# A change to a kernel

A Trainium2 kernel in Tile. Each change is traced through the code before it is run; then its result is given, and at the end why.

## The inputs

From the reference program:

~~~python
D_MODEL = 1024
BATCH = 1
SEQ = 1024
DEPTH = 2
MEM_LEN = 256
EPS = 1e-6
GLA_HEADS = 4
GLA_DV = 96
GLA_DK = 48
GLA_QK = GLA_HEADS * GLA_DK
GLA_WIDTH = GLA_HEADS * GLA_DV
GLA_GATE_RANK = 16
GLA_TAU = 16.0
GLA_CHUNK = 64
CONV_WIDTH = 256
CONV_K = 3
MLA_HEADS = 6
MLA_NOPE = 64
MLA_ROPE = 32
MLA_V = 64
MLA_Q_RANK = 256
MLA_KV_RANK = 256
MLA_WIDTH = MLA_HEADS * MLA_V
ROPE_BASE = 10000.0
Q_BLOCK = 128
D_MIX = GLA_WIDTH + CONV_WIDTH + MLA_WIDTH
MEM_HEADS = 4
MEM_HEAD_DIM = 128
MEM_INNER = MEM_HEADS * MEM_HEAD_DIM
IN_SPLITS = (GLA_QK, GLA_QK, GLA_WIDTH, GLA_GATE_RANK, GLA_WIDTH,
             CONV_WIDTH, CONV_WIDTH, CONV_WIDTH, CONV_WIDTH,
             MLA_Q_RANK, MLA_KV_RANK, MLA_ROPE, MLA_WIDTH)
IN_WIDTH = sum(IN_SPLITS)
kernel_name = 'hybrid_gla_shortconv_mla_memory_trunk'
_drawn_inputs = setup_inputs
def setup_inputs(seed: int = 0) -> dict:
    key = jax.random.key(seed)
    ks = jax.random.split(key, 24)
    f32 = jnp.float32
    def dense(k, fan_in, fan_out):
        return jax.random.normal(k, (DEPTH, fan_in, fan_out), f32) * (fan_in ** -0.5)
    def gain(k, n):
        return 1.0 + 0.02 * jax.random.normal(k, (DEPTH, n), f32)
    x = jax.random.normal(ks[0], (BATCH, SEQ, D_MODEL), f32)
    mem = jax.random.normal(ks[1], (BATCH, MEM_LEN, D_MODEL), f32)
    offset = jax.random.randint(ks[2], (BATCH, 1), 0, 1024, dtype=jnp.int32)
    positions = jnp.arange(SEQ, dtype=jnp.int32)[None, :] + offset
    return {
        'x': x,
        'mem': mem,
        'positions': positions,
        'norm_mix': gain(ks[3], D_MODEL),
        'w_in': dense(ks[4], D_MODEL, IN_WIDTH),
        'gla_w_gate': dense(ks[5], GLA_GATE_RANK, GLA_QK),
        'gla_b_gate': 0.02 * jax.random.normal(ks[6], (DEPTH, GLA_QK), f32),
        'gla_norm': gain(ks[7], GLA_DV),
        'conv_w': jax.random.normal(ks[8], (DEPTH, CONV_K, CONV_WIDTH), f32) * (CONV_K ** -0.5),
        'mla_q_norm': gain(ks[9], MLA_Q_RANK),
        'mla_w_uq': dense(ks[10], MLA_Q_RANK, MLA_HEADS * (MLA_NOPE + MLA_ROPE)),
        'mla_kv_norm': gain(ks[11], MLA_KV_RANK),
        'mla_w_ukv': dense(ks[12], MLA_KV_RANK, MLA_HEADS * (MLA_NOPE + MLA_V)),
        'w_out': dense(ks[13], D_MIX, D_MODEL),
        'norm_xattn': gain(ks[14], D_MODEL),
        'norm_mem': gain(ks[15], D_MODEL),
        'mem_wq': dense(ks[16], D_MODEL, MEM_INNER),
        'mem_wk': dense(ks[17], D_MODEL, MEM_INNER),
        'mem_wv': dense(ks[18], D_MODEL, MEM_INNER),
        'mem_wo': dense(ks[19], MEM_INNER, D_MODEL),
        'norm_final': 1.0 + 0.02 * jax.random.normal(ks[20], (D_MODEL,), f32),
    }
def setup_inputs(seed=0):
    import zlib
    import numpy as np
    out = dict(_drawn_inputs(seed))
    spreads = {}
    factors = {'gla_b_gate': 8.0,
     'gla_norm': 5.538,
     'mla_q_norm': 8.0,
     'mla_kv_norm': 8.0,
     'norm_xattn': 8.0,
     'norm_mem': 8.0,
     'norm_final': 2.95}
    for name, (base, spread) in spreads.items():
        noise = np.random.default_rng([zlib.crc32(name.encode()), seed]).standard_normal(out[name].shape)
        drawn = base * np.exp(spread * noise) if base else spread * noise
        out[name] = __import__('jax').numpy.asarray(drawn.astype(out[name].dtype))
    for name, factor in factors.items():
        out[name] = (out[name] * factor).astype(out[name].dtype)
    return out
~~~

## The kernel

This version passes the check below. Parts that the changes do not touch are left out, as marked.

~~~python
import math
from contextlib import ExitStack
import numpy as np
import concourse.bass as bass
import concourse.tile as tile
from concourse import mybir
from concourse._compat import with_exitstack
F32 = mybir.dt.float32
F32R = mybir.dt.float32r
I32 = mybir.dt.int32
U32 = mybir.dt.uint32
AF = mybir.ActivationFunctionType
ALU = mybir.AluOpType
AX = mybir.AxisListType
P = 128
D = 1024
S = 1024
NT = S // P
KT = D // P
DEPTH = 2
MEM = 256
EPS = 1e-6
DK = 48
DV = 96
CH = 64
TAU = 16.0
HEADS = 6
MHEADS = 4
SCALE = 1.0 / math.sqrt(96)
XSCALE = 1.0 / math.sqrt(128)
NWIN = 25
NEG = -1e30
def weave(*gens):
    live = [[g, n, 0.0] for g, n in gens]
    while live:
        for item in list(live):
            item[2] += item[1]
            while item[2] >= 1.0:
                item[2] -= 1.0
                try:
                    next(item[0])
                except StopIteration:
                    live.remove(item)
                    break
def chain(*gens):
    for g in gens:
        yield from g
def run(g):
    for _ in g:
        pass
BUFS = {"s": 60, "p": 9, "pt": 4, "tq": 1}
BANKS = {"mm": 1, "S": 4, "t": 2, "v": 1}
PAIR = {
# ... lines 54 to 58 left out
ON_VECTOR = {
    "win": (3,), "acc": (0, 2), "conv": (0, 2), "gla": (1, 3), "q": (0,), "mla": (0, 2),
    "sp": (0, 2), "wk": (0, 2), "wv": (0, 2), "wq": (0, 2),
}
class Sink:
    def __init__(self, k, name):
        self.k, self.name, self.t = k, name, [None, None]
    def tile(self, c):
        self.t[c] = self.k.g(f"{self.name}_{c}")
        return self.t[c]
    def done(self, c):
        pass
class GateSink(Sink):
    def __init__(self, k, dram, name):
        super().__init__(k, name)
        self.dram = dram
    def tile(self, c):
        self.t[c] = self.k.g(f"{self.name}_{c}", tag="pt")
        return self.t[c]
    def done(self, c):
        self.k.silu(self.t[c], f"{self.name}s_{c}")
        self.k.nc.sync.dma_start(self.dram[c], self.t[c])
PAIRS = ((20, 21), (18, 19), (10, 11), (13, 12), (14, 15), (17, 16))
class Trunk:
    def __init__(self, ctx, tc, A, depth=DEPTH, dbg=None):
        self.tc = tc
        self.nc = tc.nc
        self.A = A
        self.depth = depth
        self.dbg = dbg or {}
        self.cp = ctx.enter_context(tc.tile_pool(name="cp", bufs=1))
        self.sp = ctx.enter_context(tc.tile_pool(name="sp", bufs=1))
        self.wp = ctx.enter_context(tc.tile_pool(name="wp", bufs=1))
        self.mp = ctx.enter_context(tc.tile_pool(name="mp", bufs=1))
        self.dp = ctx.enter_context(tc.tile_pool(name="dp", bufs=1, space=bass.MemoryType.DRAM))
        self.pp = ctx.enter_context(tc.tile_pool(name="pp", bufs=1, space=bass.MemoryType.PSUM))
    def g(self, name, dtype=F32, tag="s", shape=None):
        return self.sp.tile(shape or [P, 512], dtype, tag=tag, bufs=BUFS[tag], name=name)
    def g2(self, name, dtype=F32, tag="s"):
        return [self.g(f"{name}_{c}", dtype, tag) for c in range(2)]
    def parts(self, name):
        return self.g2(name + "_h", F32R), self.g2(name + "_l", F32R)
    def psum(self, tag, name, shape=None):
        return self.pp.tile(shape or [P, 512], F32, tag=tag, bufs=BANKS[tag], name=name)
    def small(self, name, n=4):
        return self.mp.tile([P, n], F32, tag="small", bufs=16, name=name)
    def wraw(self, ap, shape, name):
        raw = self.wp.tile(shape, F32, tag="wr", bufs=4, name=name + "_r")
        self.nc.sync.dma_start(raw, ap)
        return raw
    def wsplit(self, raw, shape, name, eng=None, pin=False):
        hi = self.wp.tile(shape, F32R, tag="w", bufs=6, name=name + "_h")
        lo = self.wp.tile(shape, F32R, tag="w", bufs=6, name=name + "_l")
        ins = self.nc.scalar.copy(hi, raw)
        if pin:
            self.tc.keep_in_program_order(ins)
        n = shape[1]
        step = max(1, n // 2)
        for a in range(0, n, step):
            b = slice(a, a + step)
            self.sub(eng or self.nc.gpsimd, lo[:, b], raw[:, b], hi[:, b])
        return hi, lo
    def wload(self, ap, shape, name, eng=None):
        return self.wsplit(self.wraw(ap, shape, name), shape, name, eng)
    def wtile(self, ap, name, k=KT, eng=None):
        hi, lo = self.wload(ap.rearrange("p (k c) -> p k c", k=k), [P, k, ap.shape[1] // k], name, eng)
        return lambda kk: (hi[:, kk, :], lo[:, kk, :])
    def pick(self, what, n):
        return self.nc.vector if n % 4 in ON_VECTOR[what] else self.nc.gpsimd
    def sub(self, eng, lo, src, hi):
        eng.tensor_tensor(lo, src, hi.bitcast(F32), op=ALU.subtract)
    def mul(self, eng, out, a, b):
        eng.tensor_tensor(out, a, b, op=ALU.mult)
    def split(self, hi, lo, src, g=None, eng=None):
        nc = self.nc
        eng = eng or nc.vector
        if g is None:
            nc.scalar.copy(hi, src)
            self.sub(eng, lo, src, hi)
        else:
            nc.scalar.activation(hi, src, AF.Copy, scale=g)
            nc.vector.scalar_tensor_tensor(lo, src, g, hi.bitcast(F32), op0=ALU.mult, op1=ALU.subtract)
    def setup(self):
        nc, A, cp = self.nc, self.A, self.cp
        nc.scalar.preload_act_table_set("natural_log_exp_and_others")
        self.ident = cp.tile([P, P], F32, name="ident")
# ... lines 145 to 147 left out
        self.ones = cp.tile([P, P], F32R, name="ones")
        nc.vector.tensor_copy(self.ones, one)
        self.eps = cp.tile([P, 1], F32, name="eps")
        nc.vector.memset(self.eps, EPS)
        self.gains = cp.tile([P, A["gains"].shape[1]], F32, name="gains")
        nc.sync.dma_start(self.gains, A["gains"])
        self.ngbias = cp.tile([P, 2 * DEPTH], F32, name="ngbias")
    def setup2(self):
        nc, A, cp = self.nc, self.A, self.cp
        self.tri = cp.tile([P, P], F32, name="tri")
        nc.sync.dma_start(self.tri, A["c_tri"])
        self.gmask = cp.tile([P, P], F32, name="gmask")
# ... lines 160 to 162 left out
        self.cmask = cp.tile([P, 256], mybir.dt.bfloat16, name="cmask")
# ... lines 164 to 166 left out
        self.dup = cp.tile([P, P], F32R, name="dup")
# ... lines 168 to 172 left out
        for i in range(2):
            a = cp.tile([P, 2 * P], F32, name=f"atb{i}")
            nc.gpsimd.memset(a, 0.0)
            self.atb.append(a)
        self.atn = 0
    def gain(self, l, what, i=0):
        off = GOFF[(l, what)] + i
        return self.gains[:, off : off + 1]
    def rope_args(self):
        nc, A, cp = self.nc, self.A, self.cp
        self.te = cp.tile([P, S], F32, name="te")
        self.to = cp.tile([P, S], F32, name="to")
# ... lines 185 to 212 left out
    def rope_tables(self):
        nc = self.nc
        for c in range(2):
            cs = slice(c * 512, c * 512 + 512)
            src = self.ang[64 * c : 64 * c + 64]
            nc.scalar.activation(self.te[64:128, cs], src, AF.Sin)
            nc.scalar.activation(self.to[0:64, cs], src, AF.Sin)
        ins = nc.scalar.preload_act_table_set("natural_log_exp_and_others")
        self.tc.keep_in_program_order(ins)
    def rstd_half(self, acc, out, n, name, scale=None, tag="mm"):
        nc = self.nc
        ps = self.psum(tag, f"{name}_ms")
        hi, lo = self.g(f"{name}_ah", F32R, "pt"), self.g(f"{name}_al", F32R, "pt")
        self.split(hi, lo, acc)
        nc.tensor.matmul(ps, self.ones, hi, start=True, stop=False)
        nc.tensor.matmul(ps, self.ones, lo, start=False, stop=True)
        nc.scalar.activation(out, ps, AF.Ln, scale=1.0 / n, bias=self.eps)
        nc.scalar.activation(out, out, AF.Exp, scale=-0.5)
        if scale is not None:
            nc.vector.tensor_scalar(out, out, scale, None, op0=ALU.mult)
    def begin_stream(self, l, what):
        self.xn = []
        self.acc = None
        self.norm_of = (l, what)
    def absorb(self, m, ht, c, name, src=None, acc_eng=None, tag="pt"):
        nc = self.nc
        l, what = self.norm_of
        if c == 0:
            self.xn.append(([None, None], [None, None]))
            if m == 0:
                self.acc = self.g2(f"{name}_acc", tag="p")
        for i, n in enumerate("hl"):
            self.xn[m][i][c] = self.g(f"{name}_x{m}_{n}{c}", F32R)
        xh, xl = self.xn[m]
        s = ht if src is None else src
        self.split(xh[c], xl[c], s, self.gain(l, what, m))
        if m == 0:
            nc.scalar.activation(self.acc[c], s, AF.Square)
        else:
            sq = self.g(f"{name}_sq{m}_{c}", tag=tag)
            nc.scalar.activation(sq, s, AF.Square)
            (acc_eng or self.pick("acc", m)).tensor_tensor(
                self.acc[c], self.acc[c], sq, op=ALU.add
            )
        nc.sync.dma_start(self.hd[m][c], ht)
    def mm3(self, ps, a, b, first, last, **k):
        nc = self.nc
        nc.tensor.matmul(ps, a[0], b[0], start=first, stop=False, **k)
        nc.tensor.matmul(ps, a[0], b[1], start=False, stop=False, **k)
        nc.tensor.matmul(ps, a[1], b[0], start=False, stop=last, **k)
    def proj(self, ps, w, xs, c):
        n = len(xs)
        for k in range(n):
            xh, xl = xs[k]
            self.mm3(ps, w(k), (xh[c], xl[c]), k == 0, k == n - 1)
    def prelude(self):
        nc, A = self.nc, self.A
        self.hd = [[self.dp.tile([P, 512], F32, name=f"hd{m}_{c}") for c in range(2)] for m in range(KT)]
        xt = [None] * NT
        def load(c, f):
            for t in range(4 * c, 4 * c + 4):
                if f == 0:
                    xt[t] = [None, None]
                xt[t][f] = self.g(f"x{t}_{f}")
                nc.sync.dma_start(xt[t][f], A["x"][t * P : (t + 1) * P, f * 512 : f * 512 + 512])
        shape = [P, KT, P]
        def first(i):
            return self.wraw(A["w_in"][0, i].rearrange("p (k c) -> p k c", k=KT), shape, f"win0_{i}")
        def split(i):
            hi, lo = self.wsplit(raws[i], shape, f"win0_{i}", pin=True)
            self.first.append(lambda k: (hi[:, k, :], lo[:, k, :]))
# ... lines 284 to 308 left out
    def mem_prelude(self):
        nc, A = self.nc, self.A
        self.memd = [self.dp.tile([P, 2, MEM], F32, name=f"memd{g}") for g in range(4)]
        ms = []
        for t in range(2):
            s = self.g2(f"mem{t}")
            r = self.small(f"memr{t}", 2)
            for f in range(2):
# ... lines 317 to 339 left out
    def win(self, l, i, name, dst, tags=("mm", "S")):
        if l == 0 and i < 3:
            w = self.first[i]
        else:
            w = self.wtile(self.A["w_in"][l, i], f"win{l}_{i}", eng=self.pick("win", i))
        for c in range(2):
            ps = self.psum(tags[c], f"{name}_ps{c}")
            self.proj(ps, w, self.x1, c)
            self.nc.vector.tensor_tensor(dst(c), ps, self.R[c], op=ALU.mult)
            yield
    def silu(self, g, name):
        nc = self.nc
        tmp = self.g(name, tag="pt")
        nc.scalar.activation(tmp, g, AF.Abs)
        nc.scalar.activation(tmp, tmp, AF.Exp, scale=-1.0)
        nc.scalar.activation(tmp, tmp, AF.Ln, bias=1.0)
        nc.vector.scalar_tensor_tensor(tmp, g, 0.0, tmp, op0=ALU.min, op1=ALU.subtract)
        nc.scalar.activation(tmp, tmp, AF.Exp)
        self.mul(nc.gpsimd, g, g, tmp)
    def gate(self, l, i, dram, name):
        gs = []
        def dst(c):
            gs.append(self.g(f"{name}_{c}", tag="pt"))
            return gs[-1]
        n = 0
        for _ in self.win(l, i, name, dst, PAIR[name[:2]]):
            self.silu(gs[n], f"{name}s_{n}")
            self.nc.sync.dma_start(dram[n], gs[n])
            n += 1
            yield
# ... lines 370 to 387 left out
    def s_parts(self, l, j):
        nc = self.nc
        self.Sp[j] = []
        for k in range(4):
            raw = self.g(f"sr{l}_{j}_{k}", tag="pt")
            nc.sync.dma_start(raw, self.sd[j][k])
            hi, lo = self.g(f"sh{l}_{j}_{k}", F32R), self.g(f"sl{l}_{j}_{k}", F32R)
            self.split(hi, lo, raw, eng=self.pick("sp", k))
            self.Sp[j].append((hi, lo))
            yield
    def prod(self, ps, w, xs, first):
        for k, x in enumerate(xs):
            self.mm3(ps, w(k), x, first and k == 0, k == len(xs) - 1, skip_group_check=True)
    def w_first(self, l, n):
# ... lines 402 to 414 left out
        w4 = self.wp.tile(sh, F32R, tag="w", bufs=6, name=f"w4_{l}_{n}")
# ... lines 416 to 418 left out
    def w_second(self, l, n, j):
# ... lines 420 to 422 left out
        r = self.wp.tile(sh, F32, tag="wr", bufs=4, name=f"w2r{l}_{n}_{j}")
# ... lines 424 to 431 left out
        hi = self.wp.tile(sh, F32R, tag="w", bufs=6, name=f"w2h{l}_{n}_{j}")
        lo = self.wp.tile(sh, F32R, tag="w", bufs=6, name=f"w2l{l}_{n}_{j}")
# ... lines 434 to 437 left out
    def wave1(self, l):
# ... lines 439 to 442 left out
        for n in range(len(PAIRS)):
# ... lines 444 to 461 left out
            nc.vector.tensor_tensor(s.tile(0), x, self.R[0], op=ALU.mult)
            s.done(0)
            yield
    def spilled(self, l, name, dram):
        t = self.g(name, tag="p")
        self.nc.sync.dma_start(t, dram)
        return t
    def wave2(self, l, pairs):
        nc = self.nc
        s2, s3 = self.Sp[1], self.Sp[2]
        w, x, p1 = {}, {}, {}
        def head(n):
            w[n] = self.w_second(l, n, 0)
            x[n] = self.psum(("S", "mm", "S", "t")[n % 4], f"vx{l}_{n}")
            p1[n] = self.spilled(l, f"q1_{l}_{n}", self.pd[n][0])
            self.prod(x[n], w[n][0], s2, True)
            u = self.g(f"u2_{l}_{n}", tag="pt")
            nc.vector.tensor_tensor(u, x[n], p1[n], op=ALU.add)
            nc.sync.dma_start(self.ud[n][0], u)
        head(pairs[0])
        yield
        for n in pairs:
            if n != pairs[-1]:
                head(n + 1)
                yield
            p4 = self.spilled(l, f"q4_{l}_{n}", self.pd[n][1])
            self.prod(x[n], w[n][1], s3, False)
            u = self.g(f"u3_{l}_{n}", tag="pt")
            nc.vector.tensor_tensor(u, x[n], p1[n], op=ALU.add)
            nc.sync.dma_start(self.ud[n][1], u)
            k = self.sink[PAIRS[n][0]]
            nc.gpsimd.tensor_tensor(k.tile(1), u, p4, op=ALU.add)
            k.done(1)
            yield
    def wave3(self, l, pairs):
        nc = self.nc
        s1, s4 = self.Sp[0], self.Sp[3]
        w, y = {}, {}
        def head(n):
            w[n] = self.w_second(l, n, 1)
            y[n] = self.psum(("S", "mm", "S", "t")[n % 4], f"vy{l}_{n}")
            u3 = self.spilled(l, f"v3_{l}_{n}", self.ud[n][1])
            self.prod(y[n], w[n][0], s1, True)
            k = self.sink[PAIRS[n][1]]
            nc.vector.tensor_tensor(k.tile(1), y[n], u3, op=ALU.add)
        head(pairs[0])
        yield
        for n in pairs:
            if n != pairs[-1]:
                head(n + 1)
                yield
            u2 = self.spilled(l, f"v2_{l}_{n}", self.ud[n][0])
            self.prod(y[n], w[n][1], s4, False)
            k = self.sink[PAIRS[n][1]]
            nc.vector.tensor_tensor(k.tile(0), y[n], u2, op=ALU.add)
            k.done(0)
            k.done(1)
            yield
            if n in self.after:
                yield from self.after[n]
    def sinks(self, l):
        self.sink = {}
        for j in range(2):
            self.sink[13 + 4 * j] = GateSink(self, self.cgd[j], f"cg{l}_{j}")
            for i in range(3):
                self.sink[10 + 4 * j + i] = Sink(self, f"c{i}{l}_{j}")
        for i in range(18, 22):
            self.sink[i] = Sink(self, f"lat{l}_{i}")
    def in_q(self, l, p, tags=("mm", "S")):
        self.gq[p] = self.g2(f"gq{l}_{p}")
        yield from self.win(l, 5 * p, f"gq{l}_{p}", lambda c: self.gq[p][c], tags)
    def in_k(self, l, p, tags=("mm", "S")):
        self.gk[p] = self.g2(f"gk{l}_{p}")
        yield from self.win(l, 5 * p + 1, f"gk{l}_{p}", lambda c: self.gk[p][c], tags)
    def in_v(self, l, f, tags=("mm", "S")):
        self.vf[f] = self.g2(f"vf{l}_{f}")
        yield from self.win(l, 2 + f, f"gv{l}_{f}", lambda c: self.vf[f][c], tags)
    def v_tokens(self, l):
        nc = self.nc
        for t in range(NT):
            ps = self.psum("t", f"gvt{l}_{t}")
            for f in range(3):
                nc.tensor.transpose(
                    ps[:, f * P : (f + 1) * P], self.vf[f][t // 4][:, (t % 4) * P : (t % 4 + 1) * P], self.ident
                )
            self.gv[t] = self.g(f"gv{l}_{t}", shape=[P, 384])
            nc.scalar.copy(self.gv[t], ps[:, :384])
            if t % 2 == 1:
                yield
    def gla_front(self, l, p):
        nc = self.nc
        bias = self.gain(l, "gbias", p)
        tot = self.mp.tile([P, 2 * NT], F32, tag="tot", bufs=2, name=f"tot{l}_{p}")
        dec = self.mp.tile([P, NT], F32, tag="dec", bufs=2, name=f"dec{l}_{p}")
        self.dec[p] = dec
        q0 = self.gq[p]
        q1 = self.g2(f"gq1_{l}_{p}")
        for c in range(2):
            a = self.g(f"gla_a{l}_{p}_{c}", tag="p")
# ... lines 561 to 593 left out
    def gla_start(self, l):
# ... lines 595 to 600 left out
        self.sub(nc.vector, self.wg[64:80], raw[64:80], self.wg[64:80])
        self.glr = self.g2(f"glr{l}", F32R)
        for c in range(2):
            z, q = self.glr[c], self.gq[0][c]
            nc.scalar.copy(z[0:80], q[0:80])
            self.sub(nc.vector, z[32:48], q[0:16], z[0:16])
            nc.scalar.copy(z[64:80], q[0:16])
        self.kr = self.g2(f"kr{l}")
        for c in range(2):
            for dst, (q, r) in enumerate(((0, 64), (1, 0), (1, 0), (0, 64))):
                nc.sync.dma_start(self.kr[c][dst * 16 : dst * 16 + 16], self.gq[q][c][r : r + 16])
    def gla_body(self, l, p):
        nc = self.nc
        q, k, dec = self.gq[p], self.gk[p], self.dec[p]
        Q = None
        st = None
        for t in range(NT):
            c = t // 4
            ts = slice((t % 4) * P, (t % 4 + 1) * P)
            if t % 4 == 0:
                ps = self.psum("t", f"kTps{l}_{p}_{t}")
                for j in range(4):
                    nc.tensor.transpose(ps[:, j * P : (j + 1) * P], k[c][:, j * P : (j + 1) * P], self.ident)
                kT = self.g(f"kT{l}_{p}_{t}", shape=[P, 4, P])
                nc.scalar.copy(kT, ps.rearrange("p (j c) -> p j c", j=4))
            gv = self.gv[t]
            pair = slice(2 * p * DV, 2 * (p + 1) * DV)
            at = self.psum("S", f"at{l}_{p}_{t}")
            for h in range(2):
                nc.tensor.matmul(at[:, h * P : (h + 1) * P], k[c][:, ts], q[h][c][:, ts], start=True, stop=True)
            ab = self.atb[self.atn % 2]
            self.atn += 1
            nc.vector.copy_predicated(
                ab.rearrange("p (h c) -> p h c", h=2),
                self.gmask.bitcast(U32).rearrange("p (o c) -> p o c", o=1).broadcast_to([P, 2, P]),
                at[:, : 2 * P].rearrange("p (h c) -> p h c", h=2),
            )
            if t % 2 == 0:
                osb = self.g(f"osb{l}_{p}_{t}", tag="p", shape=[P, 2, 192])
            o = self.psum("v", f"o{l}_{p}_{t}")
            for h in range(2):
                oc = slice(h * DV, (h + 1) * DV)
                nc.tensor.matmul(
                    o[:, oc], ab[:, h * P : (h + 1) * P], gv[:, (2 * p + h) * DV : (2 * p + h + 1) * DV],
                    start=True, stop=st is None, skip_group_check=True,
                )
                if st is not None:
                    nc.tensor.matmul(
                        o[:, oc], q[h][c][:, ts], st[:, oc], start=False, stop=True, skip_group_check=True,
                    )
            if t < NT - 1:
                u = self.psum("S", f"up{l}_{p}_{t}")
                nc.tensor.matmul(u[:, 0:192], kT[:, t % 4, :], gv[:, pair], start=True, stop=True)
                if Q is None:
                    Q = self.mp.tile([P, 192], F32, tag="Q", bufs=2, name=f"Q{l}_{p}")
                    nc.vector.tensor_copy(Q, u[:, 0:192])
                else:
                    nc.vector.scalar_tensor_tensor(
                        Q, Q, dec[:, t - 1 : t], u[:, 0:192], op0=ALU.mult, op1=ALU.add
                    )
                st = self.mp.tile([P, 192], F32, tag="st", bufs=3, name=f"st{l}_{p}_{t}")
                nc.scalar.activation(st, Q, AF.Copy, scale=dec[:, t : t + 1])
            nc.scalar.copy(osb[:, t % 2, :], o[:, 0:192])
            if t % 2 == 1:
                sq = self.g(f"osq{l}_{p}_{t}", tag="p", shape=[P, 2, 192])
                self.mul(nc.gpsimd, sq, osb, osb)
                ms = self.small(f"oms{l}_{p}_{t}", 4)
                nc.vector.tensor_reduce(ms, sq.rearrange("p t (h d) -> p (t h) d", d=DV), axis=AX.X, op=ALU.add)
                nc.scalar.activation(ms, ms, AF.Ln, scale=1.0 / DV, bias=self.eps)
                nc.scalar.activation(ms, ms, AF.Exp, scale=-0.5)
                for j in range(2):
                    tt = t - 1 + j
                    ov = self.gv[tt][:, 192 * p : 192 * p + 192]
                    nc.vector.tensor_tensor(
                        ov.rearrange("p (h d) -> p h d", d=DV), osb[:, j].rearrange("p (h d) -> p h d", d=DV),
                        ms[:, 2 * j : 2 * j + 2].rearrange("p (a o) -> p a o", o=1).broadcast_to([P, 2, DV]),
                        op=ALU.mult,
                    )
                    nc.sync.dma_start(self.god[tt][:, 192 * p : 192 * p + 192], ov)
                yield
    def gla_mix(self, l):
        nc = self.nc
        for j in range(2):
            hi, lo = self.parts(f"mix{l}_{3 + j}")
            for c in range(2):
                self.split(hi[c], lo[c], self.cy[j][c], eng=self.pick("conv", 2 * j + c))
            self.mix[3 + j] = (hi, lo)
            yield
        for c in range(2):
            go = []
            for j in range(4):
                go.append(self.g(f"go{l}_{c}_{j}", shape=[P, 384]))
                nc.sync.dma_start(go[j], self.god[4 * c + j])
            for f in range(3):
                if c == 0:
                    self.mix[f] = self.parts(f"mix{l}_{f}")
                hi, lo = self.mix[f]
                gt = self.g(f"ggl{l}_{f}_{c}", tag="p")
                nc.sync.dma_start(gt, self.ggd[f][c])
                ps = self.psum("t", f"gmps{l}_{f}_{c}")
                for j in range(4):
                    nc.tensor.transpose(ps[:, j * P : (j + 1) * P], go[j][:, f * P : (f + 1) * P], self.ident)
                nc.vector.scalar_tensor_tensor(gt, ps, self.gain(l, "gnorm", f), gt, op0=ALU.mult, op1=ALU.mult)
                self.split(hi[c], lo[c], gt, eng=self.pick("gla", f + c))
                yield
    def conv(self, l, j):
        nc = self.nc
        cc, ch, cb = (self.sink[10 + 4 * j + i].t for i in (0, 1, 2))
        y = self.g2(f"cy{l}_{j}")
        self.cy[j] = y
        w = [self.gain(l, "conv", 2 * k + j) for k in range(3)]
        for c in range(2):
            self.mul(nc.gpsimd, cc[c], cc[c], ch[c])
            nc.scalar.activation(y[c], cc[c], AF.Copy, scale=w[2])
            for s in (1, 2):
                nc.vector.scalar_tensor_tensor(
                    y[c][:, s:], cc[c][:, : 512 - s], w[2 - s], y[c][:, s:], op0=ALU.mult, op1=ALU.add
                )
                if c == 1:
                    nc.vector.scalar_tensor_tensor(
                        y[1][:, :s], cc[0][:, 512 - s :], w[2 - s], y[1][:, :s], op0=ALU.mult, op1=ALU.add
                    )
            yield
        for c in range(2):
            g = self.g(f"cgl{l}_{j}_{c}", tag="pt")
            nc.sync.dma_start(g, self.cgd[j][c])
            self.mul(nc.gpsimd, g, g, cb[c])
            self.mul(nc.gpsimd, y[c], y[c], g)
            yield
    def latent(self, l, what, base):
        nc = self.nc
        raw = [self.sink[base + i].t for i in range(2)]
        acc = self.g2(f"{what}acc{l}", tag="pt")
        for i in range(2):
            for c in range(2):
                if i == 0:
                    nc.scalar.activation(acc[c], raw[i][c], AF.Square)
                else:
                    sq = self.g(f"{what}sq{l}_{c}", tag="pt")
                    nc.scalar.activation(sq, raw[i][c], AF.Square)
                    nc.vector.tensor_tensor(acc[c], acc[c], sq, op=ALU.add)
        yield
        parts = [self.parts(f"{what}p{l}_{i}") for i in range(2)]
        setattr(self, what, parts)
        for c in range(2):
            self.rstd_half(acc[c], acc[c], 256, f"{what}{l}_{c}", tag="S")
            for i in range(2):
                hi, lo = parts[i]
                nc.vector.tensor_tensor(raw[i][c], raw[i][c], acc[c], op=ALU.mult)
                self.split(hi[c], lo[c], raw[i][c], self.gain(l, what, i))
        yield
    def krope(self, l):
        nc = self.nc
        for c in range(2):
            kr = self.kr[c]
            cs = slice(c * 512, c * 512 + 512)
            nc.vector.tensor_tensor(kr[0:64], kr[0:64], self.to[0:64, cs], op=ALU.mult)
            ps = self.psum("t", f"yps{l}_{c}")
            parts = self.g(f"krp{l}_{c}", F32R, "pt")
            nc.scalar.copy(parts[0:64], kr[0:64])
            self.sub(nc.vector, parts[64:128], kr[0:64], parts[0:64])
            nc.tensor.matmul(ps, self.dup, parts, start=True, stop=True)
            yh = self.g(f"yh{l}_{c}", F32R, "pt")
            yl = self.g(f"yl{l}_{c}", F32R, "pt")
            nc.scalar.activation(yh, ps, AF.Copy, scale=SCALE)
            nc.vector.scalar_tensor_tensor(yl, ps, SCALE, yh.bitcast(F32), op0=ALU.mult, op1=ALU.subtract)
            for i, t in enumerate((yh, yl)):
                nc.sync.dma_start(self.yd[i][c], t.bitcast(F32))
            yield
    def mla_w(self, l, i):
        hi, lo = self.wload(
            self.A["w_lat"][l, i].rearrange("p (k c) -> p k c", k=2), [P, 2, 384], f"wlat{l}_{i}"
        )
        return lambda k, a, b: (hi[:, k, a:b], lo[:, k, a:b])
    def mla_v(self, l):
        nc = self.nc
        wv = self.mla_w(l, 3)
        self.V = []
        for t in range(NT):
            ts = slice((t % 4) * P, (t % 4 + 1) * P)
            ps = self.psum(("mm", "v", "S")[t % 3], f"Vps{l}_{t}")
            for k in range(2):
                a = tuple(x[t // 4][:, ts] for x in self.ckv[k])
                self.mm3(ps[:, :384], a, wv(k, 0, 384), k == 0, k == 1)
            self.V.append(self.g(f"V{l}_{t}", shape=[P, 384]))
            nc.scalar.copy(self.V[t], ps[:, :384])
            yield
    def mla_k(self, l, p):
        nc = self.nc
        ks = [self.parts(f"k{l}_{2 * p + h}") for h in range(2)]
        for c in range(2):
            ps = self.psum("v" if p else "S", f"kps{l}_{p}_{c}")
            self.proj(ps, lambda k: self.wkn(k, p * P, (p + 1) * P), self.ckv, c)
            for h in range(2):
                hs = slice(64 * h, 64 * h + 64)
                kh, kl = ks[h]
                nc.scalar.activation(kh[c][hs], ps[hs], AF.Copy, scale=SCALE)
                nc.vector.scalar_tensor_tensor(
                    kl[c][hs], ps[hs], SCALE, kh[c][hs].bitcast(F32), op0=ALU.mult, op1=ALU.subtract
                )
                ys = slice(64 - 64 * h, 128 - 64 * h)
                for i in range(2):
                    nc.sync.dma_start(ks[h][i][c][ys].bitcast(F32), self.yd[i][c][ys])
            yield
        self.kp[2 * p], self.kp[2 * p + 1] = ks
    def mla_q(self, l, h):
        nc = self.nc
        qs = self.parts(f"q{l}_{h}")
        self.qp[h] = qs
        if h % 3 == 0:
            self.wuq = self.mla_w(l, h // 3)
        w = self.wuq
        j = h % 3
        tab = self.te if h % 2 == 0 else self.to
        for c in range(2):
            cs = slice(c * 512, c * 512 + 512)
            ps = self.psum("v" if c and h in (3, 5) else "S", f"qps{l}_{h}_{c}")
            self.proj(ps, lambda k: w(k, j * P, (j + 1) * P), self.cq, c)
            tq = self.g(f"tq{l}_{h}_{c}", tag="tq")
            nc.vector.tensor_tensor(tq, ps, tab[:, cs], op=ALU.mult)
            self.split(qs[0][c], qs[1][c], tq, eng=self.pick("q", 2 * (h % 2) + c))
            yield
    def mla_rows(self, l, h, ip):
        nc = self.nc
        qp, kp = self.qp[h], self.kp[h]
        prob = []
        for i in (2 * ip, 2 * ip + 1):
            width = (i + 1) * P
            qs = slice((i % 4) * P, (i % 4 + 1) * P)
            a = (qp[0][i // 4][:, qs], qp[1][i // 4][:, qs])
            nb = (width + 511) // 512
            nm = self.small(f"nm{l}_{h}_{i}", 2)
            sps = []
            for b in range(nb):
                w = min(512, width - b * 512)
                ps = self.psum("S", f"s{l}_{h}_{i}_{b}")
                self.mm3(ps[:, :w], a, (kp[0][b][:, :w], kp[1][b][:, :w]), True, True)
                if b == nb - 1:
                    nc.vector.tensor_tensor(ps[:, w - P : w], ps[:, w - P : w], self.tri, op=ALU.add)
                nc.vector.tensor_reduce(nm[:, b : b + 1], ps[:, :w], axis=AX.X, op=ALU.max, negate=True)
                sps.append((ps, w))
            sm = self.small(f"sm{l}_{h}_{i}", 2)
            if nb == 2:
                nc.vector.tensor_tensor(nm[:, 0:1], nm[:, 0:1], nm[:, 1:2], op=ALU.min)
            pr = []
            for b, (ps, w) in enumerate(sps):
                x = self.g(f"p{l}_{h}_{i}_{b}", tag="p")
                nc.scalar.activation(x[:, :w], ps[:, :w], AF.Exp, bias=nm[:, 0:1], accum_out=sm[:, b : b + 1])
                pr.append(x)
            if nb == 2:
                nc.vector.tensor_tensor(sm[:, 0:1], sm[:, 0:1], sm[:, 1:2], op=ALU.add)
            nc.vector.reciprocal(sm[:, 0:1], sm[:, 0:1])
            for b, (ps, w) in enumerate(sps):
                nc.gpsimd.tensor_scalar(
                    pr[b][:, :w], pr[b][:, :w], sm[:, 0:1], 1.0, op0=ALU.mult, op1=ALU.mult
                )
            prob.append(pr)
            yield
        self.prob[(h, ip)] = prob
    def mla_tail(self, l, h, ip):
        nc = self.nc
        p, hh = h // 2, h % 2
        nk = 2 * ip + 2
# ... lines 864 to 899 left out
        if hh == 0:
            self.tq = self.mp.tile([P, 256], F32, tag="avt", bufs=2, name=f"avt{l}_{p}_{ip}")
# ... lines 902 to 912 left out
    def mla_pair_begin(self, l, p):
        nc = self.nc
        self.mgp = self.g2(f"mgl{l}_{p}")
        for c in range(2):
            nc.sync.dma_start(self.mgp[c], self.mgd[p][c])
        self.mix[5 + p] = self.parts(f"mix{l}_{5 + p}")
    def mla_qk(self, l, p):
        yield from self.mla_k(l, p)
        for h in (2 * p, 2 * p + 1):
            yield from self.mla_q(l, h)
    def mla(self, l):
# ... lines 924 to 928 left out
        gm = self.gla_mix(l)
        next(vg)
        yield from self.mla_rows(l, *units[0])
        nxt = None
        for n, (h, ip) in enumerate(units):
# ... lines 934 to 945 left out
            if nxt is not None:
                for _ in range(2):
                    if next(nxt, "end") == "end":
                        nxt = None
                        break
            yield from self.mla_tail(l, h, ip)
            if n >= 18:
                next(gm, None)
        yield from gm
    def res_in(self, m, name):
        hr = self.g2(f"{name}{m}", tag="p")
        for c in range(2):
            self.nc.sync.dma_start(hr[c], self.hd[m][c])
        return hr
    def out_tile(self, m, w, xs, name, tags):
        nc = self.nc
        hr = self.res_in(m, name + "r")
        for c in range(2):
            ps = self.psum(tags[c], f"{name}_ps{m}_{c}")
            self.proj(ps, w, xs, c)
            nc.vector.tensor_tensor(hr[c], ps, hr[c], op=ALU.add)
            self.absorb(m, hr[c], c, name)
            yield
    def out_proj(self, l):
        self.begin_stream(l, "xattn")
        for m in range(KT):
            w = self.wtile(self.A["w_out"][l, m], f"wout{l}_{m}")
            yield from self.out_tile(m, w, self.mix, f"op{l}", PAIR["op"])
# ... lines 974 to 1010 left out
    def x_q(self, l, h):
        nc = self.nc
        w = self.wtile(self.A["w_mem"][l, 8 + h], f"wq{l}_{h}", eng=self.pick("wq", h))
        qs = self.parts(f"xq{l}_{h}")
        self.xq[h] = qs
        for c in range(2):
            ps = self.psum(PAIR["xq" if h else "xq0"][c], f"xqps{l}_{h}_{c}")
            self.proj(ps, w, self.x2, c)
            tq = self.g(f"xtq{l}_{h}_{c}", tag="tq")
            nc.vector.tensor_tensor(tq, ps, self.R[c], op=ALU.mult)
            self.split(qs[0][c], qs[1][c], tq)
            yield
# ... lines 1023 to 1045 left out
        pt = self.psum("t", f"xpt{l}_{h}_{c}_{tp}")
# ... lines 1047 to 1069 left out
    def x_heads(self, l, after=iter(())):
        self.prob = {}
        units = [(h, c, tp) for h in range(MHEADS) for c in range(2) for tp in range(2)]
        nxt = chain(*(self.x_q(l, h) for h in range(1, MHEADS)))
        yield from self.x_rows(l, *units[0])
        yield from self.x_rows(l, *units[1])
        for n, u in enumerate(units):
            if n % 2 == 0:
                next(nxt, None)
            if n + 2 < len(units):
                yield from self.x_rows(l, *units[n + 2])
            if n == len(units) - 3:
                next(after, None)
            yield from self.x_tail(l, *u)
    def x_out(self, l):
        self.begin_stream(l + 1, "mix")
        for m in range(KT):
            if m % 2 == 0:
                hi, lo = self.wload(
                    self.A["w_mem"][l, 12 + m // 2].rearrange("p (k c) -> p k c", k=8), [P, 8, P], f"wo{l}_{m}"
                )
            w = lambda k: (hi[:, (m % 2) * 4 + k, :], lo[:, (m % 2) * 4 + k, :])
            yield from self.out_tile(m, w, self.ot, f"xo{l}", PAIR["xo"])
    def x_final(self, l, out):
        nc = self.nc
        nf = self.g2("nf")
        for c in range(2):
            nc.sync.dma_start(nf[c], self.A["norm_final"][:, c * 512 : c * 512 + 512].broadcast_to([P, 512]))
        hs = []
        for m in range(KT):
            s = self.g2(f"hf{m}")
            for c in range(2):
                nc.sync.dma_start(s[c], self.hd[m][c])
            hs.append(s)
        w = []
        for nh in range(2):
            for g in range(2):
                if nh == 0:
                    f = self.wtile(self.A["w_mem"][l, 12 + g], f"wof_{nh}_{g}", k=2)
                    w += [f(0), f(1)]
                    continue
                for j in range(2):
                    raw = self.g(f"wof_r{g}_{j}")
                    nc.sync.dma_start(raw, self.A["w_mem"][l, 14 + g][:, j * 512 : j * 512 + 512])
                    hi, lo = self.g(f"wof_h{g}_{j}", F32R), self.g(f"wof_l{g}_{j}", F32R)
                    self.split(hi, lo, raw, eng=nc.gpsimd)
                    w.append((hi, lo))
        yield
        for t in range(NT):
            c = t // 4
            ts = slice((t % 4) * P, (t % 4 + 1) * P)
            r = self.small(f"fr{t}", 2)
            pss = [self.psum(PAIR["fin"][nh] if t % 3 == 2 else "S", f"fps{t}_{nh}") for nh in range(2)]
            for nh, ps in enumerate(pss):
                for j in range(4):
                    nc.tensor.matmul(
                        ps[:, j * P : (j + 1) * P], hs[nh * 4 + j][c][:, ts], self.ident, is_transpose=True,
                        start=(j == 0), stop=False, skip_group_check=True,
                    )
            for ks in (range(3), range(3, 4)) if t == 0 else (range(4),):
                for nh, ps in enumerate(pss):
                    for k in ks:
                        a = tuple(x[c][:, ts] for x in self.ot[k])
                        self.mm3(ps, a, w[nh * 4 + k], False, k == 3, skip_group_check=True)
                if t == 0 and ks[0] == 0:
                    yield
            for nh, ps in enumerate(pss):
                sq = self.g(f"fsq{t}_{nh}", tag="pt")
                nc.scalar.activation(sq, ps, AF.Square, accum_out=r[:, nh : nh + 1])
            nc.vector.tensor_tensor(r[:, 0:1], r[:, 0:1], r[:, 1:2], op=ALU.add)
            nc.scalar.activation(r[:, 0:1], r[:, 0:1], AF.Ln, scale=1.0 / D, bias=self.eps)
            nc.scalar.activation(r[:, 0:1], r[:, 0:1], AF.Exp, scale=-0.5)
            for nh, ps in enumerate(pss):
                y = self.g(f"fh{t}_{nh}", tag="p")
                nc.vector.scalar_tensor_tensor(y, ps, r[:, 0:1], nf[nh], op0=ALU.mult, op1=ALU.mult)
                nc.sync.dma_start(out[t * P : (t + 1) * P, nh * 512 : nh * 512 + 512], y)
            yield
    def dump(self, key):
        if key in self.dbg:
            for m in range(KT):
                for c in range(2):
                    self.nc.sync.dma_start(
                        self.dbg[key][m * P : (m + 1) * P, c * 512 : c * 512 + 512], self.hd[m][c]
                    )
    def dram(self, name, n, shape):
        return [self.dp.tile(shape, F32, name=f"{name}{i}") for i in range(n)]
    def go(self, out):
        tc = self.tc
        self.mgd = [self.dram(f"mgd{i}_", 2, [P, 512]) for i in range(3)]
        self.ggd = [self.dram(f"ggd{i}_", 2, [P, 512]) for i in range(3)]
        self.cgd = [self.dram(f"cgd{i}_", 2, [P, 512]) for i in range(2)]
        self.sd = [self.dram(f"sd{j}_", 4, [P, 512]) for j in range(4)]
        self.pd = [self.dram(f"pd{n}_", 2, [P, 512]) for n in range(len(PAIRS))]
        self.ud = [self.dram(f"ud{n}_", 2, [P, 512]) for n in range(len(PAIRS))]
        self.wtd = self.dram("wtd", len(PAIRS), [P, KT, P])
        self.god = self.dram("god", NT, [P, 384])
        self.yd = [self.dram(f"yd{i}_", 2, [P, 512]) for i in range(2)]
        self.setup()
        self.prelude()
        self.setup2()
        self.layers(out)
    def layers(self, out):
        for l in range(self.depth):
            self.x1 = self.xn
            self.mix = [None] * KT
            self.cy = [None] * 2
            self.gq, self.gk = [None, None], [None, None]
            self.R = self.acc
            for c in range(2):
                self.rstd_half(self.acc[c], self.R[c], D, f"n1_{l}_{c}", tag="t")
            self.vf = [None] * 3
            self.gv = [None] * NT
            head = [self.in_q(l, 0, ("S", "S")), self.in_k(l, 0, ("S", "S")), self.in_v(l, 0, ("mm", "v"))]
            weave(*((g, 1) for g in head))
            run(self.in_q(l, 1, PAIR["q1"]))
            if l == 0:
                run(self.mem_prelude())
            run(self.in_k(l, 1, PAIR["k1"]))
            if l == 0:
                self.rope_args()
            self.gla_start(l)
            self.sinks(l)
            self.Sp = [None] * 4
            gates = [self.gate(l, 22 + i, self.mgd[i], f"mg{l}_{i}") for i in range(3)]
            gates += [self.gate(l, 7 + i, self.ggd[i], f"gg{l}_{i}") for i in range(3)]
            values = chain(*(self.in_v(l, f, PAIR["gv"]) for f in (1, 2)), gates[0])
            weave((values, 0.75), (chain(self.gla_front(l, 0), self.gla_front(l, 1)), 1))
            vt = self.v_tokens(l)
            next(vt)
            next(gates[1])
            run(vt)
            sides = self.a_side(l)
            first = self.wave1(l)
            fill = chain(*gates[1:])
            parts = chain(self.s_parts(l, 1), self.s_parts(l, 2))
            bodies = [self.gla_body(l, 0), self.gla_body(l, 1)]
            for r in range(4):
                for b in bodies:
                    next(b, None)
                    next(sides, None)
                    if r > 1:
                        next(parts, None)
                        next(parts, None)
                    for _ in range(2):
                        if next(fill, 0) == 0:
                            next(first, None)
                            next(first, None)
            for b in bodies:
                run(b)
            run(sides)
            weave((first, 1), (parts, 1))
            if l == 0:
                self.rope_tables()
            self.kp = [None] * HEADS
            self.qp = [None] * HEADS
            self.after = {
                1: chain(self.latent(l, "ckv", 20), self.latent(l, "cq", 18)),
                3: self.conv(l, 0),
            }
            weave((self.wave2(l, (0, 1)), 1), (chain(self.s_parts(l, 0), self.s_parts(l, 3)), 2))
            run(self.wave3(l, (0, 1)))
            rest = self.wave2(l, (2, 3, 4, 5))
            for _ in range(6):
                next(rest)
            self.wkn = self.mla_w(l, 2)
            run(self.krope(l))
            run(rest)
            third = self.wave3(l, (2, 3, 4, 5))
            weave((third, 1), (self.mla_k(l, 0), 0.25))
            run(self.conv(l, 1))
            run(self.mla(l))
            run(self.out_proj(l))
            self.dump(f"mix{l}")
            self.x2 = self.xn
            self.R = self.acc
            for c in range(2):
                self.rstd_half(self.acc[c], self.R[c], D, f"n2_{l}_{c}", scale=XSCALE, tag="t")
            self.xq = [None] * MHEADS
            self.ot = [None] * MHEADS
            mem_kv = self.mem_kv(l)
            next(mem_kv)
            run(self.x_q(l, 0))
            run(mem_kv)
            last = l == self.depth - 1 == DEPTH - 1
            out_gen = self.x_final(l, out) if last else self.x_out(l)
            run(self.x_heads(l, out_gen if last else iter(())))
            run(out_gen)
            if not last:
                self.dump(f"xat{l}")
@with_exitstack
def tile_trunk(ctx: ExitStack, tc: tile.TileContext, A, out, depth=DEPTH, dbg=None):
    Trunk(ctx, tc, A, depth, dbg).go(out)
def _gain_layout():
    off, n = {}, 0
    for l in range(DEPTH):
        for what, k in (
            ("mix", 8), ("xattn", 8), ("mem", 8), ("cq", 2), ("ckv", 2),
            ("conv", 6), ("gbias", 2), ("gqs", 2), ("gnorm", 3),
        ):
            off[(l, what)] = n
            n += k
    off["rope"] = n
    n += 4
    return off, n
GOFF, NGAIN = _gain_layout()
def _reduction():
    def pieces(c, bits, count):
        out = []
        for i in range(count - 1):
            e = math.floor(math.log2(c)) - bits + 1
            p = math.floor(c / 2.0**e) * 2.0**e
            out.append(p)
            c -= p
        out.append(float(np.float32(c)))
        return out
    from fractions import Fraction
    two_pi_hi = 2 * math.pi
    steps = []
    big = two_pi_hi * 4096
    steps.append((float(np.float32(1 / big)), pieces(big, 6, 7)))
    steps.append((float(np.float32(1 / two_pi_hi)), pieces(two_pi_hi, 11, 4)))
    return steps
RED = _reduction()
def _columns():
    o = {}
    acc = 0
    for name, n in (
        ("gq", 192), ("gk", 192), ("gv", 384), ("glr", 16), ("ggate", 384), ("cc", 256), ("cb", 256),
        ("ch", 256), ("cgate", 256), ("cq", 256), ("ckv", 256), ("kr", 32), ("mgate", 384),
    ):
        o[name] = list(range(acc, acc + n))
        acc += n
    z16 = [-1] * 16
    slots = {("gq", 0): o["glr"], ("gq", 1): o["kr"][:16], ("gq", 2): o["kr"][16:]}
    tiles = []
    for p in range(2):
        for w in ("gq", "gk"):
            cols = []
            for h in (2 * p, 2 * p + 1):
                cols += slots.get((w, h), z16) + o[w][h * DK : (h + 1) * DK]
            tiles.append(cols)
        if p == 0:
            tiles += [o["gv"][j * P : (j + 1) * P] for j in range(3)]
    tiles += [o["ggate"][j * P : (j + 1) * P] for j in range(3)]
    for j in range(2):
        for w in ("cc", "ch", "cb", "cgate"):
            tiles.append(o[w][j * P : (j + 1) * P])
    for w in ("cq", "ckv", "mgate"):
        for j in range(len(o[w]) // P):
            tiles.append(o[w][j * P : (j + 1) * P])
    return tiles
def _take(w, cols):
    cols = np.asarray(cols)
    out = np.zeros((w.shape[0], len(cols)), w.dtype)
    out[:, cols >= 0] = w[:, cols[cols >= 0]]
    return out
def _ktile(w):
    k, n = w.shape
    return w.reshape(k // P, P, n).transpose(1, 0, 2).reshape(P, -1)
def layout(i):
    f = lambda n: np.asarray(i[n])
    tiles = _columns()
    w_in = f("w_in")
    a = {}
    wi = np.zeros((DEPTH, NWIN, P, 1024), w_in.dtype)
    for l in range(DEPTH):
        wi[l] = np.stack([_ktile(_take(w_in[l], c)) for c in tiles])
    a["w_in"] = wi
    uq, ukv = f("mla_w_uq"), f("mla_w_ukv")
    lat = []
    for l in range(DEPTH):
        q = []
        for h in range(HEADS):
            c = list(range(h * 96, h * 96 + 96))
            nope, x1, x2 = c[:64], c[64:80], c[80:96]
            q += nope + x1 + x2 + x2 + x1 if h % 2 == 0 else x1 + x2 + x2 + x1 + nope
        kn = [h * 128 + d for h in range(HEADS) for d in range(64)]
        v = [h * 128 + 64 + d for h in range(HEADS) for d in range(64)]
        lat.append(
            np.stack([_ktile(uq[l][:, q[:384]]), _ktile(uq[l][:, q[384:]]), _ktile(ukv[l][:, kn]), _ktile(ukv[l][:, v])])
        )
    a["w_lat"] = np.stack(lat)
    wo = f("w_out")
    a["w_out"] = np.stack([np.stack([_ktile(wo[l][:, m * P : (m + 1) * P]) for m in range(KT)]) for l in range(DEPTH)])
    mem = []
    for l in range(DEPTH):
        b = [_ktile(f("mem_wk")[l][:, h * P : (h + 1) * P]) for h in range(MHEADS)]
        b += [_ktile(f("mem_wv")[l][g * 256 : (g + 1) * 256]) for g in range(4)]
        b += [_ktile(f("mem_wq")[l][:, h * P : (h + 1) * P]) for h in range(MHEADS)]
        w = f("mem_wo")[l]
        if l < DEPTH - 1:
            for m in range(0, KT, 2):
                b.append(np.concatenate([_ktile(w[:, (m + j) * P : (m + j + 1) * P]) for j in range(2)], axis=1))
        else:
# ... lines 1364 to 1381 left out
    for l in range(DEPTH):
        def put(what, cols):
            o = GOFF[(l, what)]
            g[:, o : o + cols.shape[1]] = cols
        put("mix", f("norm_mix")[l].reshape(8, P).T)
        put("xattn", f("norm_xattn")[l].reshape(8, P).T)
        put("mem", f("norm_mem")[l].reshape(8, P).T)
        put("cq", f("mla_q_norm")[l].reshape(2, P).T)
        put("ckv", f("mla_kv_norm")[l].reshape(2, P).T)
        put("conv", f("conv_w")[l].reshape(6, P).T)
        put("gbias", gb[l].T)
# ... lines 1393 to 1422 left out
def kernel(**inputs):
# ... lines 1424 to 1427 left out
    for name, v in layout(inputs).items():
        arrays[f"in_{name}"] = v
        A[name] = nc.dram_tensor(f"in_{name}", v.shape, mybir.dt.from_np(v.dtype), kind="ExternalInput").ap()
    out = nc.dram_tensor("out_0", (S, D), F32, kind="ExternalOutput").ap()
# ... lines 1432 to 1436 left out
~~~

## The check

Each version is built for the chip and then run in the instruction-level simulator with its race detector on. The run must end, and the outputs must be finite and agree with the reference within bounds. A version can fail by a data race, a semaphore race, a deadlock, NaN or inf, wrong values, a read of memory that it has not written, or a refusal by the build. The simulator fills memory that was never written with NaN and refuses most reads of bytes that still belong to an earlier tile. Tile gives a tile its slot at its first write; tiles of one tag take their slots in the order in which the code first writes them, while other ready work may be reordered; a deadlock over slots is found when the kernel is built.

## Change 1, to the kernel above

~~~diff
--- before.py
+++ after.py
@@ -730,7 +730,7 @@
     def latent(self, l, what, base):
         nc = self.nc
         raw = [self.sink[base + i].t for i in range(2)]
-        acc = self.g2(f"{what}acc{l}", tag="pt")
+        acc = self.g2(f"{what}acc{l}", tag="p")
         for i in range(2):
             for c in range(2):
                 if i == 0:
@@ -1223,14 +1223,18 @@
             self.kp = [None] * HEADS
             self.qp = [None] * HEADS
             self.after = {
-                1: chain(self.latent(l, "ckv", 20), self.latent(l, "cq", 18)),
                 3: self.conv(l, 0),
             }
             weave((self.wave2(l, (0, 1)), 1), (chain(self.s_parts(l, 0), self.s_parts(l, 3)), 2))
             run(self.wave3(l, (0, 1)))
             rest = self.wave2(l, (2, 3, 4, 5))
-            for _ in range(6):
-                next(rest)
+            latents = [self.latent(l, "ckv", 20), self.latent(l, "cq", 18)]
+            for g in latents:
+                next(g)
+            for g in latents:
+                for _ in range(3):
+                    next(rest)
+                run(g)
             self.wkn = self.mla_w(l, 2)
             run(self.krope(l))
             run(rest)
~~~

### Trace

1. The diff, in order.
- `latent`: the two `acc` tiles, [P,512] F32, move from tag `pt` (4 slots) to tag `p` (9 slots).
- `layers`: key 1 leaves `self.after`. The two latents no longer run at the end of `wave3(l, (0, 1))`. Both run to their first yield before `rest` starts; ckv is finished after three steps of `rest`, cq after six. They touch `s`, `p` and `pt` slots, `S` PSUM banks, and the names `self.ckv` and `self.cq`.

2. Are the raw tiles written before they are read? `raw = [self.sink[base + i].t ...]` runs at the first `next(g)`. PAIRS 0 and 1 are (20,21) and (18,19). The first elements get `tile(0)` in `wave1` and `k.tile(1)` in `wave2(l, (0, 1))`. The second elements get both halves in `wave3(l, (0, 1))`, which `run` drains first. All eight halves exist.

3. Does dropping key 1 break `wave3`? `if n in self.after` is false for n=1, so the generator simply ends. Key 3 still starts `conv(l, 0)`, which uses sinks 10 to 12 and no latent.

4. Steps of `rest`: 1 is head(2), 2 is head(3), 3 is body 2, then ckv is completed. Step 4 is head(4), 5 is body 3, 6 is head(5), then cq is completed. Six steps are taken, as before, so `mla_w(l, 2)` and `krope` meet the same weights, with w[4] and w[5] pending. The `w` and `wr` demand there is unchanged. The inside of `w_second` is left out, but its order against `mla_w` is unchanged.

5. Can tag `p` deadlock? After the first halves there are four accs. Steps 1 to 3 add `q1_2`, `q1_3` and `q4_2`: 7 of 9. Older holders include `self.R`, last used in `win` and `wave1`, and the `q1`/`q4` and `v2`/`v3` spills of pairs 0 and 1, consumed by finished adds. None waits on later work. After ckv, its two accs go, and `q1_2` and `q4_2` are released by body 2. Then 2 cq accs, `q1_3`, `q1_4`, `q4_3` and `q1_5` make 6. The tag closes with room.

6. Can tag `pt` deadlock? With accs in `pt`, both suspended latents would have held all 4 slots. Now `sq` is consumed by the next add, `u2` ends in its DMA, `u3` in its DMA and the GpSimd add into `k.tile(1)`, and `k.tile(1)` for sink 13 ends in `silu` and its DMA. `rstd_half` needs 2 (`ah`, `al`), released by the matmuls. No suspended generator here holds a `pt` tile.

7. Tag `s`, 60 slots. At the start of `rest`: `Sp` is 4·4·2 = 32, `kr` 2, raws 8, and 10_0 and 14_0 2, total 44. Sinks 13 and 17 are in `pt`. Body 2 adds 10_1: 45. The ckv parts, 2·4 = 8, give 53; its four raws then leave 49. The cq parts give 57, falling to 53. The earlier order peaked at 56 by the same count. Does a hidden holder fill three more? x1 ends with `wave1`, and the gla tiles end with the drained bodies, whose outputs go to `self.god`. The printed lines show no other live `s` tile, so 57 fits.

8. PSUM. The `x[n]` tags by n%4 are: 2 on `S`, 3 on `t`, 4 on `S`, 5 on `mm`. At ckv completion x[3] is open on `t` and `S` has x[2] finished; two `rstd_half` banks fit. At cq completion x[4] holds one `S` bank and x[5] `mm`; three `S` banks remain for two short uses. Could a `start=True` in `rstd_half` clear an open group? The Trainium skill's PSUM page limits that clear to the written bank and quadrants, and live tiles never share a bank. `krope` uses `t`, free after body 3.

9. Values and readers. Each generator keeps its own `acc`, `raw` and `parts`. Ln, Exp and the multiplication read the completed squares, since the four Square/add steps precede the yield. `run(g)` reaches `setattr(self, what, parts)` for both before `mla_k(l, 0)` reads `self.ckv` and `mla_q` reads `self.cq`. The rewritten raws have no other reader. Tile orders the conflicting accesses to these tiles by its dependency tracking.

10. Operands: `acc` keeps its dtype, shape and memory. Square, Ln and Exp were already used at this place, after `rope_tables` restores `natural_log_exp_and_others`. The `p` pool size is unchanged.

11. Weighing: only scheduling and slot choice change. The riskiest access is the cq parts' first write at 57 of 60 `s` slots while four cq raws live; the ckv raws, already consumed by `self.split(hi[c], lo[c], raw[i][c], ...)`, close it. The `p` peak of 7 closes the other. The forecast is a pass.

Verdict before the run: it passes the check (chance of passing: 88 in 100).

### Result

The version passed the check.

## Why change 1 passed

A near version deadlocked:

~~~text
DeadlockException: Deadlock detected!
Tile cqsq0_0_2749 (needed by I-2750, InstActivation from kernel.py::740) is waiting for a slot of tag 'pt' of pool 'sp' (bufs=4); all of that tag's slots are held by ckvacc0_0_2735, ckvacc0_1_2736, cqacc0_0_2745, cqacc0_1_2746.
Tile w2h0_5_0_2924 (needed by I-2926, InstTensorCopy from kernel.py::434) is waiting for a slot of tag 'w' of pool 'wp' (bufs=6); all of that tag's slots are held by w2h0_2_0_2759, w2h0_3_0_2786, w2h0_4_0_2870, w2l0_2_0_2760, w2l0_3_0_2787, w2l0_4_0_2871.
[cut]
~~~

From that version to this one:

~~~diff
--- before.py
+++ after.py
@@ -731,5 +731,5 @@
         nc = self.nc
         raw = [self.sink[base + i].t for i in range(2)]
-        acc = self.g2(f"{what}acc{l}", tag="pt")
+        acc = self.g2(f"{what}acc{l}", tag="p")
         for i in range(2):
             for c in range(2):
~~~

The place most likely to break is the suspension of both latents after their first `yield`. Each then holds two `acc` tiles for the later `rstd_half`, whose `ah` and `al` tiles still need `pt`, and the cq squares need `pt` while the ckv accs are held.

With `acc` in `pt`, `BUFS` gives four slots. The message shows `ckvacc0_0`, `ckvacc0_1`, `cqacc0_0` and `cqacc0_1` in all of them while `cqsq0_0` waits. The cq squares cannot be summed without a slot. The ckv accs are freed only after `rstd_half`, whose `ah` and `al` tiles come later in the same tag's order. That closes the cycle. The second wait, `w2h0_5_0` on tag `w`, is likely a consequence: `u2_0_2` also queues in `pt` behind `cqsq0_0`, so body 2 cannot release its weights.

`acc = self.g2(f"{what}acc{l}", tag="p")` removes the holders from `pt`. Tag `p` has nine slots; the four accs plus `q1_2`, `q1_3` and `q4_2` make seven. The `pt` users then left are short-lived.

The deciding rule is that slots of one tag are taken in code order of first write, so when all of them are held, at least one holder must be releasable without a later tile of that tag. It comes from the stated Tile rules and the message, not from a skill page. The original kernel ran ckv to its end before cq began, so every `pt` tile that the release of the ckv accs needs came before the cq accs in the tag's order.

The trace in hindsight. The forecast was right. Step 6 decided it: "both suspended latents would have held all 4 slots" matches the near version's message name for name. The step 5 peak of seven in `p` recounts correctly, as do 57 in `s` and the earlier order's 56 in step 7. Step 11 nevertheless ranks the `s` total first, although the `acc` tag was the tighter risk. Step 4 rests on the left-out inside of `w_second`, step 2 partly on left-out lines of `wave1`, and step 7 on unseen holders of `s`. The pass settles that no slot deadlock occurs in `p`, `pt`, `s` or `w`. A chip run was not run.

To carry over. When a change suspends several generators at a yield, count the tiles each holds per tag at that point, and check that the next tile of the same tag can be written before any holder's release needs a still later one.
